# A change to a kernel

A Trainium2 kernel in raw Bass. Each change is traced through the code before it is run; then its result is given, and at the end why.

## The inputs

From the reference program:

~~~python
D_MODEL = 2048
BATCH = 1
SEQ = 256
DEPTH = 2
N_HEADS = 32
HEAD_DIM = 64
SWA_KV_HEADS = 4
SWA_WINDOW = 128
Q_BLOCK = 128
NSA_KV_HEADS = 4
CMP_LEN = 32
CMP_STRIDE = 16
CMP_HIDDEN = 512
SEL_LEN = 64
SEL_TOPK = 16
NSA_WINDOW = 512
D_FF = 5632
CONV_WIDTH = 3
RMS_EPS = 1e-6
MASK_VALUE = -1e30
FORCE_VALUE = 1e30
N_MIXERS = 2
N_SWA_LAYERS = (DEPTH + 1) // 2
N_NSA_LAYERS = DEPTH // 2
SWA_IN = N_HEADS * HEAD_DIM + 2 * SWA_KV_HEADS * HEAD_DIM
NSA_IN = N_HEADS * HEAD_DIM + 6 * NSA_KV_HEADS * HEAD_DIM + 3 * N_HEADS
F32 = jnp.float32
kernel_name = 'hybrid_swa_sink_nsa_convffn'
_drawn_inputs = setup_inputs
def setup_inputs(seed: int = 0) -> dict:
    key = jax.random.key(seed)
    ks = iter(jax.random.split(key, 32))
    def rnd(shape, scale):
        return jax.random.normal(next(ks), shape, jnp.float32) * scale
    HD = N_HEADS * HEAD_DIM
    return {
        'x': rnd((BATCH, SEQ, D_MODEL), 1.0),
        'norm_g': 1.0 + rnd((DEPTH, 4, D_MODEL), 0.02),
        'swa_w_in': rnd((N_SWA_LAYERS, D_MODEL, SWA_IN), D_MODEL ** -0.5),
        'swa_b_in': rnd((N_SWA_LAYERS, SWA_IN), 0.02),
        'swa_sinks': rnd((N_SWA_LAYERS, N_HEADS), 0.5),
        'swa_w_o': rnd((N_SWA_LAYERS, HD, D_MODEL), HD ** -0.5),
        'swa_b_o': rnd((N_SWA_LAYERS, D_MODEL), 0.02),
        'nsa_w_in': rnd((N_NSA_LAYERS, D_MODEL, NSA_IN), D_MODEL ** -0.5),
        'nsa_cmp_pe': rnd((N_NSA_LAYERS, 2, CMP_LEN, HEAD_DIM), 0.1),
        'nsa_cmp_w1': rnd((N_NSA_LAYERS, 2, CMP_LEN * HEAD_DIM, CMP_HIDDEN), (CMP_LEN * HEAD_DIM) ** -0.5),
        'nsa_cmp_b1': rnd((N_NSA_LAYERS, 2, CMP_HIDDEN), 0.02),
        'nsa_cmp_w2': rnd((N_NSA_LAYERS, 2, CMP_HIDDEN, HEAD_DIM), CMP_HIDDEN ** -0.5),
        'nsa_cmp_b2': rnd((N_NSA_LAYERS, 2, HEAD_DIM), 0.02),
        'nsa_w_o': rnd((N_NSA_LAYERS, HD, D_MODEL), HD ** -0.5),
        'ffn_w_gate': rnd((DEPTH, D_MODEL, D_FF), D_MODEL ** -0.5),
        'ffn_w_up': rnd((DEPTH, D_MODEL, D_FF), D_MODEL ** -0.5),
        'ffn_conv_w': rnd((DEPTH, CONV_WIDTH, D_FF), CONV_WIDTH ** -0.5),
        'ffn_conv_b': rnd((DEPTH, D_FF), 0.02),
        'ffn_w_down': rnd((DEPTH, D_FF, D_MODEL), D_FF ** -0.5),
    }
def setup_inputs(seed=0):
    import zlib
    import numpy as np
    out = dict(_drawn_inputs(seed))
    spreads = {}
    factors = {'nsa_cmp_b1': 6.862, 'nsa_cmp_b2': 4.131, 'ffn_conv_b': 3.557}
    for name, (base, spread) in spreads.items():
        noise = np.random.default_rng([zlib.crc32(name.encode()), seed]).standard_normal(out[name].shape)
        drawn = base * np.exp(spread * noise) if base else spread * noise
        out[name] = jnp.asarray(drawn.astype(out[name].dtype))
    for name, factor in factors.items():
        out[name] = (out[name] * factor).astype(out[name].dtype)
    return out
~~~

## The kernel

This version passes the check below. Parts that the changes do not touch are left out, as marked.

~~~python
from contextlib import ExitStack
import numpy as np
import concourse.bass as bass
from concourse import mybir
F32 = mybir.dt.float32
F32R = mybir.dt.float32r
ALU = mybir.AluOpType
ACT = mybir.ActivationFunctionType
P = 128
S = 256
D = 2048
F = 5632
# ... lines 13 to 15 left out
HPG = NH // GROUPS
KT = D // P
FT = F // P
UNIT = 512
UT = UNIT // P
NF = F // UNIT
CK = 2
CW = CK * UNIT
RING = 4
CH = KT // CK
CHF = FT // CK
FC = CK * P
# ... lines 28 to 34 left out
TT = S // P
NP = 16
KV0, Q0, O0, FF0, DN0 = 0, 1, 5, 9, 31
KC1, KS1, KW1, WK1, WV1, Q1, O1, FF1, DN1 = 35, 36, 37, 38, 39, 40, 44, 48, 70
# ... lines 39 to 46 left out
LAG = 2
# ... lines 48 to 53 left out
PAIR_ROWS = 2 * NP
STACK_ROWS = 3 * PAIR_ROWS
STACK_AFTER = {3: (0,), 5: (1,), 7: (2, 3)}
LAST_STACK_BEFORE = {3: (0,), 5: (1,), 7: (2,)}
# ... lines 58 to 74 stand in the diff
    return CH * u + (CHF - CH) * longer
CHUNKS = first_chunk(UNITS)
MIXED_AT = first_chunk(KS1)
def used_up(u, c=CH - 1):
# ... lines 79 to 81 left out
def end_of(u):
    if u in (O0, O1):
        return first_chunk(u) + 14
    if u in (DN0, DN0 + 2, DN1, DN1 + 2):
        return first_chunk(u) + first_done(u)
    return first_chunk(u + 1)
def is_down(u):
    return DN0 <= u < DN0 + 4 or u >= DN1
def down_chunks(u):
    return DOWN_ORDERS[u in (DN0 + 2, DN1 + 2)]
def first_done(u):
    return max(i for i, (k, c) in enumerate(down_chunks(u)) if k == 0) + 1
def fold_at(u, n):
    return down_chunks(u).index((0, FOLDED[n]))
def fold_of(u, i):
    for n in range(FOLDS):
# ... lines 98 to 117 left out
def pair_steps():
    per, slots = len(attention_pairs(0)), CH * UT
    last = (GROUPS - 1) * per
    final = 2 * (per + LAG + 1) - 1
# ... lines 122 to 131 left out
def block_steps():
    unit = CH * UT
# ... lines 134 to 155 left out
def block_pairs(b):
    first = (2 * HPG // 2 + 1) * (b // 4) + 1 + 2 * (b % 4)
# ... lines 158 to 165 left out
def build_program(nc, x, gains, stream, b_in, b_o, sinks, conv, pe, b1, w2, b2k, b2v, w_gates, out):
    with ExitStack() as ctx:
        def sb(name, shape, dt=F32, c=ctx):
            return c.enter_context(nc.sbuf_tensor(name, [P] + shape if isinstance(shape, list) else shape, dt))
        def sem(name):
            return ctx.enter_context(nc.semaphore(name))
        sets = [ctx.enter_context(nc.psum_tensor(f"set{i}", [P, UT, 512], F32)) for i in range(2)]
# ... lines 173 to 177 left out
        whi = sb("whi", [RING, CW], F32R)
        wlo = sb("wlo", [RING, CW], F32R)
# ... lines 180 to 182 left out
        with ExitStack() as c:
            fold_w = sb("fold_w", [4, UNIT], F32, c)
        with ExitStack() as c:
            fold_w_lo = sb("fold_w_lo", [4, UNIT], F32R, c)
# ... lines 187 to 201 left out
        conv_sb = sb("conv_sb", [2, NF, 4 * UT])
# ... lines 203 to 218 left out
        with ExitStack() as c:
            hs = sb("hs", [KT, 2 * S], F32R, c)
        with ExitStack() as c:
            with ExitStack() as c2:
                bo_rows = sb("bo_rows", [D], F32, c2)
            with ExitStack() as c2:
                fold_w_hi = sb("fold_w_hi", [4, UNIT], F32R, c2)
            sb("hold_bo", [D], F32, c)
            gain_rows = sb("gain_rows", [D], F32, c)
# ... lines 228 to 235 stand in the diff
            gate_in = sb("gate_in", [UT, S + 2], F32, c)
            gate = sb("gate", [UT, S], F32, c)
            cw = sb("cw", [UT, 4], F32, c)
# ... lines 239 to 249 stand in the diff
            with ExitStack() as c2:
                xT = sb("xT", [KT, S], F32, c2)
            with ExitStack() as c2:
                os_ = sb("os", [KT, 2 * S], F32R, c2)
            with ExitStack() as c2:
# ... lines 255 to 258 left out
            with ExitStack() as c2:
                qg = sb("qg", [UT, S], F32, c2)
            with ExitStack() as c2:
                block_f = sb("block_f", [KT, GROUPS * NC], F32, c2)
            with ExitStack() as c2:
                z_sb = sb("z_sb", [UNIT], F32, c2)
            sb("hold_q", [UT * S], F32, c)
            with ExitStack() as c2:
                k_raw = sb("k_raw", [2, 2, S], F32, c2)
                v_raw = sb("v_raw", [2, 2, S], F32, c2)
            with ExitStack() as c2:
# ... lines 270 to 275 left out
            with ExitStack() as c2:
# ... lines 277 to 286 left out
            with ExitStack() as c2:
                probs = sb("probs", [2, 2, 2, CAUSAL], F32, c2)
            with ExitStack() as c2:
# ... lines 290 to 299 left out
            with ExitStack() as c2:
                cmp_h = sb("cmp_h", [2, UT, GROUPS * NC], F32, c2)
                w2k_sb = sb("w2k_sb", [UT, P], F32, c2)
                w2v_sb = sb("w2v_sb", [UT, HD], F32, c2)
            with ExitStack() as c2:
                stack_c = sb("stack_c", [UT, S], F32R, c2)
                probs_c = sb("probs_c", [TT, HPG, NP], F32, c2)
# ... lines 307 to 312 stand in the diff
        h_hi_first, h_first = sem("h_hi_first"), sem("h_first")
        half_ready, evacuated = sem("half_ready"), sem("evacuated")
        const_in, late_in, filled = sem("const_in"), sem("late_in"), sem("filled")
        gains_in, rows_in, bo_in = sem("gains_in"), sem("rows_in"), sem("bo_in")
# ... lines 317 to 347 left out
        vc_rep_hi, turned_low = sem("vc_rep_hi"), sem("turned_low")
        v_parted, rows_merged, turned_masked = sem("v_parted"), sem("rows_merged"), sem("turned_masked")
        cmp_made, vc_rep_ready, v_staged, cmp_step = sem("cmp_made"), sem("vc_rep_ready"), sem("v_staged"), sem("cmp_step")
# ... lines 351 to 356 stand in the diff
        passed_dve, passed_pool = sem("passed_dve"), sem("passed_pool")
        out_ready, out_done = sem("out_ready"), sem("out_done")
        diag_part, last_x, out_turned, last_copied = sem("diag_part"), sem("last_x"), sem("out_turned"), sem("last_copied")
# ... lines 360 to 362 left out
        def items_before(layer, g=0):
# ... lines 364 to 417 left out
        def _(sp):
# ... lines 419 to 453 left out
            def fetch_down(u):
                for i, (k, c) in enumerate(down_chunks(u)):
# ... lines 456 to 459 left out
                    else:
                        sp.wait_ge(fold_w_made, 3 * (folds_before(u) + before + 1))
# ... lines 462 to 487 left out
        def _(pool):
# ... lines 489 to 495 left out
            nc.gpsimd.tensor_tensor(fold[:], ident[:, 0:HD], ident[:, HD:P], ALU.add).then_inc(filled, 1)
# ... lines 497 to 499 left out
            def step(ins):
                pool_sem[0] += 1
                ins.then_inc(made, 1)
                pool.wait_ge(made, pool_sem[0])
# ... lines 504 to 513 left out
            def bias_tables(layer):
# ... lines 515 to 522 left out
                if layer == 1:
# ... lines 524 to 545 left out
                    nc.gpsimd.tensor_tensor(own_pair[:], own_pair[:], own_head[:, 4:6], ALU.add).then_inc(cmp_made, 1)
# ... lines 547 to 566 left out
            for layer in range(2):
                if layer == 1:
                    pool.wait_ge(chunk_used, first_chunk(KC1))
                    nc.gpsimd.memset(blocks[0][:, :, :, GROUPS * NC:HD].bitcast(F32), 0.0).then_inc(pads_ready, 1)
                    nc.gpsimd.memset(blocks[1][:, :, :, GROUPS * NC:HD].bitcast(F32), 0.0).then_inc(pads_ready, 1)
                else:
                    pool.wait_ge(chunk_used, 2)
                if layer == 1:
                    pool.wait_ge(chunk_used, MIXED_AT + BLOCK_SPLITS[-1] + 1)
# ... lines 576 to 580 left out
                def normalize(m):
                    i, kind = pair_item(layer, m)
# ... lines 583 to 589 left out
                    for h, s in enumerate(pair_heads(layer, m)):
                        i, kind = attention_items(layer)[s]
                        if kind == "swa":
                            e = probs[:, b % 2, n, h, :]
                            nc.gpsimd.tensor_tensor(e[:, P:S], e[:, P:S], e[:, S:CAUSAL], ALU.add).then_inc(rows_merged, 1)
# ... lines 595 to 611 left out
                def next_bias(m):
# ... lines 613 to 615 left out
                    for h, s in enumerate(pair_heads(layer, m)):
                        i, kind = attention_items(layer)[s]
# ... lines 618 to 621 left out
                        t = bias_c[:].rearrange("p a b n -> p (a b n)") if kind == "cmp" else bias[:, i, :]
# ... lines 623 to 642 left out
                ff = FF0 if layer == 0 else FF1
                pool.wait_ge(chunk_used, first_chunk(ff))
                nc.gpsimd.tensor_copy(cw[:].rearrange("p a b -> p (a b)"), conv_sb[:, layer, 0, :]).then_inc(cw_ready, 1)
                with pool.Fori(1, NF) as f:
# ... lines 647 to 652 stand in the diff
            def chunk(c, last_c, g, slot, u, rhs, width, kt0, at, tile_before=None, spread=0):
                w = width
                for j in range(CK):
                    first, final = c == 0 and j == 0, c == last_c and j == CK - 1
                    r = rhs(kt0 + j)
                    def high(t):
                        cols = slice(j * UNIT + t * P, j * UNIT + (t + 1) * P)
                        return mm(sets[set_of(u)][:, t, 0:2 * w], whi[:, slot, cols], r, start=first, stop=final)
                    def low(t):
                        cols = slice(j * UNIT + t * P, j * UNIT + (t + 1) * P)
                        return mm(sets[set_of(u)][:, t, w:2 * w], wlo[:, slot, cols], r[:, 0:w], start=False, stop=False)
# ... lines 664 to 696 left out
                last.then_inc(chunk_used, 1)
            def unit(u, source, lp=None, width=S, waits=None, tile_before=None, after_chunk=None, spread=0, done=0):
                n = CH
                v = before_in_set(u)
                more_g, more_e = (lp[0] * lp[1], lp[0] * lp[2]) if lp else (0, 0)
                at = None if v is None else more_e + (UT * v + 1)
                for c in range(done, n):
                    g0 = first_chunk(u) + c
                    if waits:
                        waits(c)
                    chunk(c, n - 1, more_g + g0, g0 % RING, u, lambda kt: source[:, kt, :], width, CK * c, at,
                          tile_before, spread)
                    if after_chunk:
                        after_chunk(c)
            def token_chunk(u, k, source, c, g, tile_before=None):
# ... lines 712 to 716 left out
                for m, (j, t, i) in enumerate(turns):
# ... lines 718 to 727 left out
                    final = kt == CK * n - 1 and i == 2
# ... lines 729 to 732 left out
                ins.then_inc(chunk_used, 1)
# ... lines 734 to 738 left out
            def plain_down(u, k, c, g, first, last):
# ... lines 740 to 743 left out
                if first:
                    pe.wait_ge(evacuated, UT * (u - 1))
                pe.wait_ge(lo_ready, g + 1)
                for j, t, i in turns:
                    cols = slice(j * UNIT, (j + 1) * UNIT)
                    part = slice(S * (i == 2) + t * P, S * (i == 2) + (t + 1) * P)
                    w = wlo if i == 1 else whi
                    final = last and j == CK - 1 and i == 2
                    starts = first and j == 0 and i == 0
                    ins = mm(sets[0][:, CK * k + t, :], hid[:, CK * c + j, part], w[:, g % RING, cols], start=starts, stop=final)
                    if final and t == 0:
                        ins.then_inc(y_first, 1)
                ins.then_inc(chunk_used, 1)
            def folded_down(u, n, g):
                q = folds_before(u) + n
                kt = CK * FOLDED[n]
                first, final = n == 0, n == FOLDS - 1
                def product(bank, h_hi, h_lo, w_hi, w_lo, start, stop):
                    mm(bank, h_hi, w_hi, start=start, stop=False)
# ... lines 763 to 769 stand in the diff
                upper, lower = slice(0, UNIT), slice(UNIT, CW)
                if first:
                    pe.wait_ge(evacuated, UT * u)
                    if u in (DN0 + 2, DN1 + 2):
                        pe.wait_ge(shares_summed, 5 * (q // FOLDS))
# ... lines 775 to 782 stand in the diff
                share(2, 0, fold_w_hi[:, 0], fold_w_lo[:, 0]).then_inc(fold_used, 1)
                pe.wait_ge(fold_w_low, 2 * q + 2)
                share(1, 1, fold_w_hi[:, 2], fold_w_lo[:, 2]).then_inc(fold_used, 1)
                product(sets[0][:, 1, :], *tile(1, 1), fold_w_hi[:, 3], fold_w_lo[:, 3], False, False).then_inc(fold_used, 1)
            def add_shares(layer):
                pe.wait_ge(filled, 6)
                pe.wait_ge(share_low, TT * (layer + 1))
                for t in range(TT):
                    for part in (fold_w_hi, fold_w_lo):
                        mm(sets[0][:, CK + t, :], ident_r[:], part[:, t], start=False, stop=False)
            def down_pair(u, layer, between=None):
                order = down_chunks(u)
                held = len(order) - HELD
                for i, (k, c) in enumerate(order):
# ... lines 797 to 799 left out
                    if u in (DN0, DN1):
                        if i == 0:
                            pe.wait_ge(hid_ready, NF * layer + NF - 2)
                        elif c // 2 >= NF - 2:
                            pe.wait_ge(hid_ready, NF * layer + c // 2 + 1)
                    n = fold_of(u, i)
                    if n is None:
                        last = i + 1 in (first_done(u), len(order))
# ... lines 808 to 832 left out
            def last_chunks(u, k, source, held, between):
                for t in range(TT):
                    for m, (g, c) in enumerate(held):
# ... lines 836 to 838 left out
                        for j in range(CK):
# ... lines 840 to 842 left out
                            for i in range(3):
                                part = slice(S * (i == 2) + t * P, S * (i == 2) + (t + 1) * P)
                                w = wlo if i == 1 else whi
                                final = last and j == CK - 1 and i == 2
# ... lines 847 to 850 left out
                        if t == 1:
                            ins.then_inc(chunk_used, 1)
# ... lines 853 to 899 left out
            def first_chunks(n, u):
# ... lines 901 to 931 left out
                last.then_inc(chunk_used, 1)
# ... lines 933 to 941 left out
                last.then_inc(chunk_used, 1)
# ... lines 943 to 990 left out
            def attention(layer, host):
# ... lines 992 to 997 left out
                def scores(m, n):
                    i, kind = pair_item(layer, m)
# ... lines 1000 to 1043 left out
                def outputs(m, n):
                    i, kind = pair_item(layer, m)
# ... lines 1046 to 1108 left out
            def compress_chunk(u, c, g):
# ... lines 1110 to 1121 left out
                ins.then_inc(chunk_used, 1)
# ... lines 1123 to 1194 left out
            for layer in range(2):
                q0, o0, ff, dn = ((Q0, O0, FF0, DN0), (Q1, O1, FF1, DN1))[layer]
                n = 2 * layer
                if layer == 0:
# ... lines 1199 to 1202 left out
                    unit(KV0, hs, waits=h_waits(n))
                else:
                    first_chunks(n, KC1)
                    unit(KC1, hs, waits=h_waits(n), done=CK)
# ... lines 1207 to 1224 left out
                unit(ff, hs, waits=h_waits(n), done=CK)
# ... lines 1226 to 1247 left out
        def _(act):
            A = nc.scalar.activation
            def split(g0, more=0, turn=0):
                slot = g0 % RING
                act.wait_ge(raw_in[slot], turn + 16 * (g0 // RING + 1))
                if g0 >= RING:
                    act.wait_ge(chunk_used, more + (g0 - RING + 1))
                A(whi[:, slot, :], raw[:, slot, :], ACT.Copy).then_inc(hi_ready, 1)
            def loop_terms(lp):
                return (lp[0] * lp[1], lp[0] * (lp[1] // RING * 16), lp[0] * lp[2]) if lp else (0, 0, 0)
            def unit_first_half(u, lp=None, bias_of=None, scale=1.0, width=S, by_tile=False):
                more, _, more_e = loop_terms(lp)
                act.wait_ge(chunk_used, more + (first_chunk(u) + CH))
                st = set_of(u)
                if bias_of is None:
                    if scale == 1.0 and not by_tile:
                        A(half[:, st, :, 0:width], sets[st][:, :, 0:width], ACT.Copy).then_inc(half_ready, UT)
                    else:
                        for t in range(UT):
                            A(half[:, st, t, :], sets[st][:, t, 0:S], ACT.Copy, scale=scale).then_inc(half_ready, 1)
                else:
                    for t in range(UT):
                        A(half[:, st, t, :], sets[st][:, t, 0:S], ACT.Identity, bias=bias_of(t),
                          scale=scale).then_inc(half_ready, 1)
            def unit(u, evac, lp=None, done=RING, after_split=None, norm_next=False):
                more, turn, _ = loop_terms(lp)
                n = CH
                g0 = first_chunk(u)
                for c in range(done, n + (1 if norm_next else RING - 1)):
                    split(g0 + c, more, turn)
                    if after_split:
                        after_split(c)
                evac()
                if not norm_next:
                    split(g0 + n + RING - 1, more, turn)
            def fold_split(u, n):
# ... lines 1284 to 1301 stand in the diff
                split(g + CK + 1)
            def share_split(u):
                act.wait_ge(shares_summed, 5 * (folds_before(u) // FOLDS + 1))
                for t in range(TT):
                    A(fold_w_hi[:, t].rearrange("p (a f) -> p a f", a=CK), y[:, CH - CK:CH, t, :], ACT.Copy).then_inc(share_high, 1)
            def down_pair(u, evacs, norm_next=False):
                g0, n, done = first_chunk(u), len(down_chunks(u)), first_done(u)
                for i in range(RING, fold_at(u, 0)):
                    split(g0 + i)
                for f in range(FOLDS):
                    fold_split(u, f)
                for i in range(fold_at(u, FOLDS - 1) + RING, done + RING):
                    if norm_next and i == done + RING - 1:
# ... lines 1315 to 1317 left out
                for i in range(done + RING, n if u == DN1 + 2 else n + 1 if norm_next else n + RING - 1):
# ... lines 1319 to 1367 left out
            def split_first():
                for j in range(CK):
                    act.wait_ge((raw_first, raw_in[0])[j], 16)
                    A(whi[:, 0, j * UNIT:(j + 1) * UNIT], raw[:, 0, j * UNIT:(j + 1) * UNIT],
                      ACT.Copy).then_inc((hi_first, hi_ready)[j], 1)
# ... lines 1373 to 1413 left out
            def y_evac(u, n, k, tiles=(0, 1)):
                biased = O0 <= u < O0 + 4 or summed_apart(u)
                def evac():
                    for t in tiles:
                        act.wait_ge(y_first if t == 0 else chunk_used, 4 * n + k + 1 if t == 0 else end_of(u))
# ... lines 1419 to 1434 left out
            def attention(layer, host):
# ... lines 1436 to 1439 left out
                def copy_turned(m, h):
                    act.wait_ge(probs_turned, item(layer, m, h) + 1)
                    if pair_item(layer, m)[1] == "cmp":
# ... lines 1443 to 1445 left out
                        A(turned_c[:, 0, :], ps_turned[:, 0:S], ACT.Copy).then_inc(turned_copied, 1)
# ... lines 1447 to 1453 left out
                    A(turned[:, n, h, 0:wide], ps_turned[:, 0:wide], ACT.Copy).then_inc(turned_copied, 1)
                def copy_scores(m):
# ... lines 1456 to 1459 left out
                    A(scored_c[:], ps_scores[0][1][:, 0:S], ACT.Copy).then_inc(cmp_copied, 1)
                def exponents(m, h):
                    g, n = group_pair(layer, m)
                    i, kind = attention_items(layer)[attention_pairs(layer)[n][h]]
# ... lines 1464 to 1478 left out
                def pair_high(m):
# ... lines 1480 to 1482 left out
                    A(os_[:, g * 4 + p, 0:S], ps_o[:, 0:S], ACT.Copy).then_inc(o_hi_ready, 1)
                def twin_high(m):
                    act.wait_ge(o_ready, items_through(layer, m + 1))
                    A(os_[:, m:m + 2, 0:S], ps_o[:].rearrange("p (a s) -> p a s", a=2), ACT.Copy).then_inc(o_hi_ready, 2)
# ... lines 1487 to 1529 left out
            for layer in range(2):
                q0, o0, ff, dn = ((Q0, O0, FF0, DN0), (Q1, O1, FF1, DN1))[layer]
# ... lines 1532 to 1542 left out
                def block_high(n):
                    act.wait_ge(block_built, n + 1)
                    A(blocks[n][:, :, 0, 0:GROUPS * NC], block_f[:], ACT.Copy).then_inc(block_hi, 1)
                def gate_weights_high():
                    act.wait_ge(late_in, 64)
                    A(wg_split[:, :, 0, :], wg_raw[:], ACT.Copy).then_inc(wg_hi, 1)
                def copy_z(n):
                    act.wait_ge(chunk_used, used_up(WK1 + n))
# ... lines 1551 to 1554 left out
                    A(z_sb[:], sets[1][:, 3 * n, :], ACT.Copy).then_inc(z_ready, 1)
                def copy_gates():
                    act.wait_ge(gate_dot, 1)
                    A(gate_t[0:96, :], sets[1][0:96, 1, 0:S], ACT.Copy).then_inc(gate_half, 1)
# ... lines 1559 to 1566 left out
                def copy_values():
                    for w in range(2):
                        act.wait_ge(v_turned, 2 + w)
                        A(v_nat[:, w].rearrange("p a b -> p (a b)"), sets[1][:, 1 - w, :], ACT.Copy).then_inc(v_ready, 1)
                def after_values():
                    if layer == 0:
                        act.wait_ge(v_turned, 1)
                        A(v_nat[:, 0].rearrange("p a b -> p (a b)"), sets[1][:, 0, :], ACT.Copy).then_inc(v_ready, 1)
# ... lines 1575 to 1587 left out
                    A(vc_all[0:GROUPS * NC, :], ps_o[0:GROUPS * NC, 0:HD], ACT.Copy).then_inc(vc_ready, 1)
# ... lines 1589 to 1596 left out
                def copy_repeated():
                    act.wait_ge(vc_rep_done, 1)
                    A(vc_rep[:, 0, :], sets[1][:, 0, 0:GROUPS * HD], ACT.Copy).then_inc(vc_rep_hi, 1)
                def after_split(c):
# ... lines 1601 to 1628 left out
                else:
                    unit(q0, lambda: q_bias(q0), after_split=after_split)
# ... lines 1631 to 1635 left out
                act.wait_ge(chunk_used, first_chunk(o0))
# ... lines 1637 to 1641 left out
                output_pair(o0, [y_evac(o0 + k, n, k) for k in range(2)], attention(layer, GROUPS - 1))
                load_sqrt()
                for k in range(2, 4):
                    unit(o0 + k, y_evac(o0 + k, n, k, (0,) if k == 3 else (0, 1)), norm_next=k == 3)
# ... lines 1646 to 1652 stand in the diff
                    act.wait_ge(conv_step, f * 3 + (3 * NF * layer + 3))
                    A(gate[:], gate[:], ACT.Silu).then_inc(gate_ready, 1)
                    for c in range(CH, CH + RING - 1):
                        split(g0 + c, more, turn)
# ... lines 1657 to 1662 stand in the diff
                    ffn_pair(ff + 2, (f, 2 * CH, 2 * UT), f + 1)
                act.wait_ge(chunk_used, first_chunk(dn))
                act.dma_start(gain_rows[:], rows[n + 1].partition_broadcast(P)).then_inc(rows_in, 16)
                load_sqrt()
# ... lines 1667 to 1669 left out
            def copy_out(t, b, turned):
                act.wait_ge(out_turned, turned)
                A(out_f[:, 4 * b:4 * b + 4, t * P:(t + 1) * P], out_bank(t, b).rearrange("p (a s) -> p a s", s=P),
                  ACT.Copy).then_inc(out_ready, 1)
            for b in range(2):
                copy_out(0, b, b + 1)
            y_evac(DN1 + 3, 3, 3, (1,))()
# ... lines 1677 to 1681 left out
        def _(dve):
            V = nc.vector
            def split(g0, more=0):
                slot = g0 % RING
                dve.wait_ge(hi_ready, more + (g0 + 1))
                V.tensor_tensor(wlo[:, slot, :], raw[:, slot, :], whi[:, slot, :].bitcast(F32),
                                ALU.subtract).then_inc(lo_ready, 1)
            def loop_terms(lp):
                return (lp[0] * lp[1], lp[0] * lp[2]) if lp else (0, 0)
            def unit(u, evac, lp=None, done=RING, after_split=None, norm_next=False):
                more, _ = loop_terms(lp)
                n = CH
                g0 = first_chunk(u)
                for c in range(done, n + (1 if norm_next else RING - 1)):
                    split(g0 + c, more)
                    if after_split:
                        after_split(c)
                evac()
                if not norm_next:
                    split(g0 + n + RING - 1, more)
            def fold_split(u, n):
# ... lines 1703 to 1745 stand in the diff
                split(g + CK + 1)
            def sum_shares(u):
                k = 0 if u in (DN0, DN1) else 2
                done = 5 * (folds_before(u) // FOLDS)
# ... lines 1750 to 1753 left out
                dve.wait_ge(fold_used, 4 * (folds_before(u) + FOLDS))
                V.tensor_copy(part(k, 0), share(0)).then_inc(shares_summed, 1)
                dve.wait_ge(shares_summed, done + 1)
                V.tensor_tensor(part(k + 1, 0), share(1), part(k, 0), ALU.add).then_inc(shares_summed, 1)
                dve.wait_ge(shares_summed, done + 2)
                V.tensor_tensor(part(k, 1), share(3), part(k + 1, 0), ALU.add).then_inc(shares_summed, 1)
                dve.wait_ge(shares_summed, done + 3)
                V.tensor_tensor(part(k + 1, 1), share(2), part(k, 1), ALU.add).then_inc(shares_summed, 1)
                V.tensor_tensor(part(k + 1, 0), share(2), part(k + 1, 0), ALU.add).then_inc(shares_summed, 1)
            def share_split(u):
                for t in range(TT):
                    dve.wait_ge(share_high, TT * (u >= DN1) + t + 1)
                    V.tensor_tensor(fold_w_lo[:, t].rearrange("p (a f) -> p a f", a=CK), y[:, CH - CK:CH, t, :],
                                    fold_w_hi[:, t].bitcast(F32).rearrange("p (a f) -> p a f", a=CK),
                                    ALU.subtract).then_inc(share_low, 1)
            def down_pair(u, evacs, norm_next=False):
                g0, n, done = first_chunk(u), len(down_chunks(u)), first_done(u)
# ... lines 1771 to 1797 left out
            def token_sum(squares, squared, value):
                dve.wait_ge(squared, value)
                V.tensor_reduce(sq_total[:], squares[:], mybir.AxisListType.X, ALU.add).then_inc(total_sq, 1)
# ... lines 1801 to 1807 left out
            def part_of_y(n):
                V.tensor_reduce(y_part[:], sq_y[:, :, 0:3], mybir.AxisListType.X, ALU.add).then_inc(y_part_sum, 1)
                dve.wait_ge(y_part_sum, n + 1)
                V.tensor_scalar(y_part[:], y_part[:], 1.0 / D, EPS, ALU.mult, ALU.add).then_inc(y_part_ready, 1)
# ... lines 1812 to 1815 left out
            def low_of_part(n, gain, c, kt, t):
                k = CK * c + kt
                dve.wait_ge(h_hi_part, part_count(n, c, kt if (c, t) == (0, 1) else 1, t))
                V.scalar_tensor_tensor(hs[:, k, S + t * P:S + (t + 1) * P], turned_part(n, c, kt, t),
                                       g_sb[:, gain, k:k + 1], hs[:, k, t * P:(t + 1) * P].bitcast(F32),
                                       ALU.mult, ALU.subtract).then_inc(h_part, 1)
# ... lines 1822 to 1845 left out
            def split_first():
                for j in range(CK):
                    cols = slice(j * UNIT, (j + 1) * UNIT)
                    dve.wait_ge((hi_first, hi_ready)[j], 1)
                    V.tensor_tensor(wlo[:, 0, cols], raw[:, 0, cols], whi[:, 0, cols].bitcast(F32),
                                    ALU.subtract).then_inc((lo_first, lo_ready)[j], 1)
# ... lines 1852 to 1870 left out
            def after_q0_split(c):
# ... lines 1872 to 1884 left out
                if c == RING + 6:
                    dve.wait_ge(v_ready, 1)
                    V.tensor_tensor(v_nat[:, 0, 1, :], v_nat[:, 0, 1, :], v_nat[:, 0, 0, :], ALU.subtract).then_inc(v_parted, 1)
            def row_of_r(tiles):
                return rnorm[:].unsqueeze(1).to_broadcast([P, tiles, S])
            def bias_y(u, n, k, t):
                if is_down(u):
                    dve.wait_ge(shares_summed, 5 * (2 * (u >= DN1) + k // 2 + 1))
# ... lines 1893 to 1895 left out
                dve.wait_ge(y_first if t == 0 else chunk_used, 4 * n + k + 1 if t == 0 else end_of(u))
                V.tensor_tensor(y[:, CK * k:CK * (k + 1), t, :],
                                sets[0][:, CK * (k % 2) + t, :].rearrange("p (a f) -> p a f", a=CK), bias_row,
                                ALU.add).then_inc(evacuated, CK)
# ... lines 1900 to 1909 left out
            def y_evac(u, n, k):
                def evac():
# ... lines 1912 to 2021 left out
            def attention(layer, host):
# ... lines 2023 to 2026 left out
                def add_bias(m, h):
                    g, n = group_pair(layer, m)
                    i, kind = attention_items(layer)[attention_pairs(layer)[n][h]]
# ... lines 2030 to 2055 left out
                def reciprocals(m):
                    g = group_pair(layer, m)[0]
                    i, kind = pair_item(layer, m)
# ... lines 2059 to 2078 left out
                    if kind == "swa":
                        V.tensor_tensor(total[:, b], sums[:, b], sink_e[:, b], ALU.add).then_inc(total_ready, 2)
# ... lines 2081 to 2084 left out
                def turned_c_low(m):
                    dve.wait_ge(turned_copied, items_through(layer, m))
                    V.tensor_tensor(turned_c[:, 1, :], scored_c[:], turned_c[:, 0, :].bitcast(F32),
                                    ALU.subtract).then_inc(turned_low, 1)
                def pair_low(m):
# ... lines 2090 to 2093 left out
                    V.tensor_tensor(at_pair[:, S:2 * S], ps_o[:, 0:S], at_pair[:, 0:S].bitcast(F32),
                                    ALU.subtract).then_inc(o_read, 1)
                def twin_low(m):
                    dve.wait_ge(o_hi_ready, m + 2)
                    V.tensor_tensor(os_[:, m:m + 2, S:2 * S], ps_o[:].rearrange("p (a s) -> p a s", a=2),
                                    os_[:, m:m + 2, 0:S].bitcast(F32), ALU.subtract).then_inc(o_read, 2)
# ... lines 2100 to 2168 left out
            for layer in range(2):
                q0, o0, ff, dn = ((Q0, O0, FF0, DN0), (Q1, O1, FF1, DN1))[layer]
# ... lines 2171 to 2179 left out
                def block_low(n):
                    dve.wait_ge(block_hi, n + 1)
                    V.tensor_tensor(blocks[n][:, :, 1, 0:GROUPS * NC], block_f[:],
                                    blocks[n][:, :, 0, 0:GROUPS * NC].bitcast(F32), ALU.subtract).then_inc(block_ready, 1)
                def gate_weights_low():
                    dve.wait_ge(wg_hi, 1)
                    V.tensor_tensor(wg_split[:, :, 1, :], wg_raw[:], wg_split[:, :, 0, :].bitcast(F32),
                                    ALU.subtract).then_inc(wg_ready, 1)
                def read_kv(n):
                    dve.wait_ge(chunk_used, used_up((KS1, KW1)[n]))
# ... lines 2190 to 2194 left out
                def sum_gates():
                    dve.wait_ge(gate_half, 1)
                    V.tensor_tensor(gate_t[0:96, :], gate_t[0:96, :], sets[1][0:96, 1, S:2 * S], ALU.add).then_inc(gate_summed, 1)
                    dve.wait_ge(gate_summed, 1)
                    V.tensor_tensor(gate_t[0:96, :], gate_t[0:96, :], rnorm[0:96, :], ALU.mult).then_inc(gate_scaled, 1)
                def invert_gates():
                    dve.wait_ge(gate_exp, 1)
                    V.tensor_scalar(gates[:], gates[:], 1.0, None, ALU.add).then_inc(gate_plus, 1)
                    dve.wait_ge(gate_plus, 1)
                    V.reciprocal(gates[:], gates[:]).then_inc(gates_ready, 1)
                def repeated_low():
                    dve.wait_ge(vc_rep_hi, 1)
                    V.tensor_tensor(vc_rep[:, 1, :], sets[1][:, 0, 0:GROUPS * HD], vc_rep[:, 0, :].bitcast(F32),
                                    ALU.subtract).then_inc(vc_rep_ready, 1)
                def q_evac(u, halves=(0, 1)):
                    g = u - q0
                    for half_unit in halves:
                        if half_unit == 0:
                            dve.wait_ge(q_first, GROUPS * layer + g + 1)
                        else:
                            dve.wait_ge(chunk_used, first_chunk(u) + CH)
# ... lines 2216 to 2251 left out
                else:
                    unit(q0, lambda: q_evac(q0), after_split=after_q0_split)
                for g in range(GROUPS - 1):
                    attention_unit(q0 + 1 + g, lambda half_unit: q_evac(q0 + 1 + g, (half_unit,)), attention(layer, g))
                n = 2 * layer
                output_pair(o0, [y_evac(o0 + k, n, k) for k in range(2)], attention(layer, GROUPS - 1))
# ... lines 2258 to 2263 stand in the diff
                    scaled = f * 2 + 2 * NF * layer
                    def evac():
                        if first:
                            spread_to_rnorm(2 * layer + 1)
# ... lines 2268 to 2274 stand in the diff
                    dve.wait_ge(cw_ready, f + (NF * layer + 1))
                    for t in range(UT):
                        ins = V.tensor_scalar(gate[:, t, :], gate_in[:, t, 2:], cw[:, t, 2:3], cw[:, t, 3:4],
                                              ALU.mult, ALU.add)
                    ins.then_inc(conv_step, 1)
                    g0 = first_chunk(ff + 1)
                    for w in (1, 0):
                        split(g0 + RING + 1 - w, more)
                        dve.wait_ge(conv_step, steps + (2 - w))
                        for t in range(UT):
                            ins = V.scalar_tensor_tensor(gate[:, t, :], gate_in[:, t, w:w + S], cw[:, t, w:w + 1],
                                                         gate[:, t, :], ALU.mult, ALU.add)
# ... lines 2287 to 2291 left out
                    add_halves(ff + 1, lambda t: up[:, t, 2:], lp)
                    split(g0 + CH + RING - 1, more)
                    dve.wait_ge(evacuated, more_e + UT * (ff + 2))
                    V.tensor_tensor(up[:, :, 2:], up[:, :, 2:], row_of_r(UT), ALU.mult).then_inc(ffn_scaled, 1)
                    dve.wait_ge(ffn_scaled, scaled + 2)
                    dve.wait_ge(gate_ready, f + (NF * layer + 1))
                    V.tensor_tensor(gate[:], gate[:], up[:, :, 2:], ALU.mult).then_inc(hid_f, 1)
                    dve.wait_ge(hid_hi, f + (NF * layer + 1))
                    V.tensor_tensor(hid[:, bass.ds(f * UT, UT), S:2 * S], gate[:],
                                    hid[:, bass.ds(f * UT, UT), 0:S].bitcast(F32), ALU.subtract).then_inc(hid_ready, 1)
# ... lines 2302 to 2322 left out
    for layer in range(2):
# ... lines 2324 to 2358 left out
~~~

## The check

Each version is built for the chip and then run in the instruction-level simulator with its race detector on. The run must end, and the outputs must be finite and agree with the reference within bounds. A version can fail by a data race, a semaphore race, a deadlock, NaN or inf, wrong values, a read of memory that it has not written, or a refusal by the build. The simulator fills memory that was never written with NaN and refuses most reads of bytes that still belong to an earlier tile. The race detector takes semaphore waits and drains, with what follows from them, as order. Queue order serves between TensorE's matmuls and transposes, except in the row-tile case below; on another engine it does not order a compute instruction's write after an earlier compute instruction's read, whatever the distance. It also counts as data races, when nothing orders them, two engines on one PSUM bank and 32-partition quadrant, reads included; two matmuls from different row tiles of one tiling mode into one bank and quadrant; and two Pool instructions in which different Q7 cores both read or both write the same 16 partitions, the cores being counted from each operand's start partition. A wait on an engine's compute instruction covers its earlier compute instructions. Most reads of SBUF or PSUM bytes last written under another tensor's name are refused, padding included.

## Change 1, to the kernel above

~~~diff
--- before.py
+++ after.py
@@ -58,17 +58,18 @@
 LAST_STACK_AFTER = {7: (3,)}
 BLOCK_SPLITS = (8, 10, 12, 14)
 FIRST_PRODUCTS = 10
-FOLDED = (4, 7, 10, 13, 16, 19)
-FOLDS = len(FOLDED)
+FOLDS = 9
+FOLDED = tuple(CK * q + 1 for q in range(FOLDS))
+MADE = NF - 1
 PLAIN = [c for c in range(CHF) if c not in FOLDED]
 def down_order(lead):
     order = [(k, c) for k in range(CK) for c in PLAIN[:lead[k]]]
     for q, c in enumerate(FOLDED):
         order += [(0, c), (1, c)]
         if q < FOLDS - 1:
-            order += [(k, PLAIN[lead[k] + 2 * q + m]) for m in range(2) for k in range(CK)]
-    return order + [(k, c) for k in range(CK) for c in PLAIN[lead[k] + 2 * (FOLDS - 1):]]
-DOWN_ORDERS = down_order((5, 3)), down_order((4, 2))
+            order += [(k, PLAIN[lead[k] + q]) for k in range(CK)]
+    return order + [(k, c) for k in range(CK) for c in PLAIN[lead[k] + FOLDS - 1:]]
+DOWN_ORDERS = down_order((4, 2)), down_order((3, 1))
 OUT_PARTS = [(0, 0), (0, 1), (0, 2), (0, 3), (1, 0), (1, 1), (1, 2), (1, 3)]
 def first_chunk(u):
     longer = min(max(u - DN0, 0), 4) + min(max(u - DN1, 0), 4)
@@ -228,8 +229,8 @@
             with ExitStack() as c2:
                 y = sb("y", [CH, TT, FC], F32, c2)
             with ExitStack() as c2:
-                sb("under_hid_sum", [CH // 2, TT, FC], F32, c2)
-                hid_sum = sb("hid_sum", [CK, S], F32, c2)
+                sb("under_sums", [CH // 2, TT, FC], F32, c2)
+                sums_in = sb("sums_in", [2, 2, 4, P], F32R, c2)
         sb("hold_h", [KT * 2 * S], F32R)
         with ExitStack() as c:
             hid = sb("hid", [FT, 2 * S], F32R, c)
@@ -239,11 +240,10 @@
         with ExitStack() as c:
             sb("under_squares", [FT, 2 * S], F32, c)
             unread = sb("unread", [TT, UNIT], F32, c)
-            fold_h_hi = sb("fold_h_hi", [4, P], F32R, c)
-            with ExitStack() as c2:
-                fold_h = sb("fold_h", [4, P], F32, c2)
-            with ExitStack() as c2:
-                fold_h_lo = sb("fold_h_lo", [4, P], F32R, c2)
+        with ExitStack() as c:
+            sb("under_sums_made", [FT - 2, 2 * S], F32, c)
+            sums_both = sb("sums_both", [2, 4, P], F32R, c)
+            sums_hi, sums_lo, sums_f = sums_both[:, 0], sums_both[:, 1], sums_both[:, 1].bitcast(F32)
         with ExitStack() as c:
             out_f = sb("out_f", [KT, S], F32, c)
         with ExitStack() as c:
@@ -307,6 +307,7 @@
                 turned_c = sb("turned_c", [2, S], F32R, c2)
                 scored_c = sb("scored_c", [S], F32, c2)
         rows = nc.dram_tensor("rows", [5, D], F32, kind="Internal").ap()
+        sums_kept = nc.dram_tensor("sums_kept", [2 * MADE, P, 2, 4, P], F32R, kind="Internal").ap()
         raw_in = [sem(f"raw_in{i}") for i in range(RING)]
         hi_ready, lo_ready, chunk_used = sem("hi_ready"), sem("lo_ready"), sem("chunk_used")
         raw_first, hi_first, lo_first = sem("raw_first"), sem("hi_first"), sem("lo_first")
@@ -351,6 +352,8 @@
         stacked = sem("stacked")
         fold_w_made, fold_w_high, fold_w_low = sem("fold_w_made"), sem("fold_w_high"), sem("fold_w_low")
         fold_h_step, fold_h_made, fold_h_high, fold_h_low = sem("fold_h_step"), sem("fold_h_made"), sem("fold_h_high"), sem("fold_h_low")
+        sums_stored = sem("sums_stored")
+        sums_loaded = [sem(f"sums_loaded{i}") for i in range(2)]
         fold_used, shares_summed = sem("fold_used"), sem("shares_summed")
         share_high, share_low = sem("share_high"), sem("share_low")
         summed, ffn_scaled = sem("summed"), sem("ffn_scaled")
@@ -647,6 +650,15 @@
                     pool.wait_ge(conv_step, f * 3 + layer * 3 * NF)
                     nc.gpsimd.tensor_copy(cw[:].rearrange("p a b -> p (a b)"),
                                           conv_sb[:, layer, f, :]).then_inc(cw_ready, 1)
+                    pool.wait_ge(fold_h_low, f + MADE * layer)
+                    pool.dma_start(sums_kept[bass.ds(f + (MADE * layer - 1), 1)].rearrange("o p h a b -> p (o h) a b"),
+                                   sums_both[:]).then_inc(sums_stored, 16)
+                pool.wait_ge(sums_stored, 16 * MADE * (layer + 1))
+                pool.wait_ge(chunk_used, first_chunk(DN1 if layer else DN0))
+                for q in range(2 * FOLDS * layer, 2 * FOLDS * (layer + 1)):
+                    if q % (2 * FOLDS) > 1:
+                        pool.wait_ge(fold_used, 4 * (q - 1))
+                    pool.dma_start(sums_in[:, q % 2], sums_kept[MADE * layer + q % FOLDS]).then_inc(sums_loaded[q % 2], 16)
         @block.tensor
         def _(pe):
             mm = nc.tensor.matmul
@@ -763,7 +775,7 @@
                     mm(bank, h_hi, w_lo, start=False, stop=False)
                     return mm(bank, h_lo, w_hi, start=False, stop=stop)
                 def share(b, i, w_hi, w_lo):
-                    return product(sets[1][:, b, :], fold_h_hi[:, i], fold_h_lo[:, i], w_hi, w_lo, first, final)
+                    return product(sets[1][:, b, :], sums_in[:, q % 2, 0, i], sums_in[:, q % 2, 1, i], w_hi, w_lo, first, final)
                 def tile(j, t):
                     return hid[:, kt + j, t * P:(t + 1) * P], hid[:, kt + j, S + t * P:S + (t + 1) * P]
                 a, b = g % RING, (g + 1) % RING
@@ -775,8 +787,8 @@
                 pe.wait_ge(lo_ready, g + CK)
                 product(sets[1][:, 0, :], *tile(0, 0), whi[:, a, upper], wlo[:, a, upper], first, final)
                 product(sets[0][:, 0, :], *tile(1, 0), whi[:, a, lower], wlo[:, a, lower], False, False)
-                pe.wait_ge(fold_h_low, q + 1)
-                product(sets[0][:, 2, :], fold_h_hi[:, 3], fold_h_lo[:, 3], whi[:, b, lower], wlo[:, b, lower],
+                pe.wait_ge(sums_loaded[q % 2], 16 * (q // 2 + 1))
+                product(sets[0][:, 2, :], sums_in[:, q % 2, 0, 3], sums_in[:, q % 2, 1, 3], whi[:, b, lower], wlo[:, b, lower],
                         False, False).then_inc(chunk_used, CK)
                 pe.wait_ge(fold_w_low, 2 * q + 1)
                 share(3, 2, fold_w_hi[:, 1], fold_w_lo[:, 1]).then_inc(fold_used, 1)
@@ -1284,18 +1296,13 @@
                 q = folds_before(u) + n
                 g = first_chunk(u) + fold_at(u, n)
                 a, b = g % RING, (g + 1) % RING
-                if n > 0:
-                    split(g - CK)
-                    split(g - 1)
-                act.wait_ge(fold_h_made, q + 1)
-                A(fold_h_hi[:], fold_h[:], ACT.Copy).then_inc(fold_h_high, 1)
-                act.wait_ge(fold_w_made, 3 * q + 1)
-                A(fold_w_hi[:, 0:2], fold_w[:, 0:2], ACT.Copy).then_inc(fold_w_high, 1)
                 act.wait_ge(raw_in[a], 16 * (g // RING + 1))
                 act.wait_ge(raw_in[b], 16 * ((g + 1) // RING + 1))
                 act.wait_ge(chunk_used, g - RING + CK)
                 A(whi[:, b, UNIT:CW], raw[:, b, UNIT:CW], ACT.Copy)
                 A(whi[:, a, :], raw[:, a, :], ACT.Copy).then_inc(hi_ready, CK)
+                act.wait_ge(fold_w_made, 3 * q + 1)
+                A(fold_w_hi[:, 0:2], fold_w[:, 0:2], ACT.Copy).then_inc(fold_w_high, 1)
                 act.wait_ge(fold_w_made, 3 * q + 3)
                 A(fold_w_hi[:, 2:4], fold_w[:, 2:4], ACT.Copy).then_inc(fold_w_high, 1)
                 split(g + CK)
@@ -1646,7 +1653,12 @@
                 prenorm(2 * layer + 1, 4 * layer + 2, ff)
                 def ffn_pair(ff, lp, f, first=False):
                     more, turn, _ = loop_terms(lp)
-                    unit(ff, lambda: unit_first_half(ff, lp), lp, done=CH if first else RING)
+                    def sums_high(c):
+                        if c == RING + 4:
+                            act.wait_ge(fold_h_made, f + MADE * layer)
+                            A(sums_hi, sums_f, ACT.Copy).then_inc(fold_h_high, 1)
+                    unit(ff, lambda: unit_first_half(ff, lp), lp, done=CH if first else RING,
+                         after_split=None if first else sums_high)
                     g0 = first_chunk(ff + 1)
                     for c in range(RING, CH):
                         split(g0 + c, more, turn)
@@ -1657,6 +1669,8 @@
                     unit_first_half(ff + 1, lp)
                     split(g0 + CH + RING - 1, more, turn)
                     act.wait_ge(hid_f, f + (NF * layer + 1))
+                    if not first:
+                        act.wait_ge(sums_stored, f * 16 + 16 * MADE * layer)
                     A(hid[:, bass.ds(f * UT, UT), 0:S], gate[:], ACT.Copy).then_inc(hid_hi, 1)
                 ffn_pair(ff, None, 0, True)
                 with act.Fori(0, NF - 1) as f:
@@ -1703,43 +1717,24 @@
                 q = folds_before(u) + n
                 g = first_chunk(u) + fold_at(u, n)
                 a, b = g % RING, (g + 1) % RING
-                kt = CK * FOLDED[n]
-                h11, h21 = hid_sum[:, 0, 0:P], hid_sum[:, 0, P:S]
-                h12, h22 = hid_sum[:, 1, 0:P], hid_sum[:, 1, P:S]
                 w11, w21 = raw[:, a, 0:UNIT], raw[:, a, UNIT:CW]
                 quarters = raw[:, a:a + CK, :].rearrange("p s (j f) -> p (s j) f", j=CK)
                 if q > 0:
-                    dve.wait_ge(fold_h_made, q)
-                V.tensor_tensor(hid_sum[:], hid[:, kt:kt + CK, 0:S].bitcast(F32), hid[:, kt:kt + CK, S:2 * S].bitcast(F32),
-                                ALU.add).then_inc(fold_h_step, 1)
-                if n > 0:
-                    split(g - CK)
-                    split(g - 1)
-                if q > 0:
-                    dve.wait_ge(fold_used, 4 * (q - 1) + 3)
-                dve.wait_ge(fold_h_step, 3 * q + 1)
-                V.tensor_tensor(fold_h[:, 0], h21, h22, ALU.add).then_inc(fold_h_step, 1)
-                V.tensor_tensor(fold_h[:, 2], h11, h21, ALU.subtract)
-                dve.wait_ge(fold_h_step, 3 * q + 2)
-                V.tensor_tensor(fold_h[:, 1], fold_h[:, 0], h11, ALU.subtract).then_inc(fold_h_step, 1)
-                dve.wait_ge(fold_h_step, 3 * q + 3)
-                V.tensor_tensor(fold_h[:, 3], h12, fold_h[:, 1], ALU.subtract).then_inc(fold_h_made, 1)
+                    dve.wait_ge(fold_used, 4 * (q - 1) + 2)
                 dve.wait_ge(raw_in[a], 16 * (g // RING + 1))
                 dve.wait_ge(raw_in[b], 16 * ((g + 1) // RING + 1))
                 V.tensor_tensor(fold_w[:, 0:2], quarters[:, 2:4], quarters[:, 0:3:2], ALU.subtract).then_inc(fold_w_made, 1)
-                dve.wait_ge(fold_h_high, q + 1)
-                V.tensor_tensor(fold_h_lo[:], fold_h[:], fold_h_hi[:].bitcast(F32), ALU.subtract).then_inc(fold_h_low, 1)
                 if q > 0:
                     dve.wait_ge(fold_used, 4 * q)
                 dve.wait_ge(fold_w_made, 3 * q + 1)
                 V.tensor_tensor(fold_w[:, 2], fold_w[:, 1], w11, ALU.add).then_inc(fold_w_made, 1)
                 dve.wait_ge(fold_w_made, 3 * q + 2)
                 V.tensor_tensor(fold_w[:, 3], w21, fold_w[:, 2], ALU.subtract).then_inc(fold_w_made, 1)
-                dve.wait_ge(fold_w_high, 2 * q + 1)
-                V.tensor_tensor(fold_w_lo[:, 0:2], fold_w[:, 0:2], fold_w_hi[:, 0:2].bitcast(F32), ALU.subtract).then_inc(fold_w_low, 1)
                 dve.wait_ge(hi_ready, g + CK)
                 V.tensor_tensor(wlo[:, b, UNIT:CW], raw[:, b, UNIT:CW], whi[:, b, UNIT:CW].bitcast(F32), ALU.subtract)
                 V.tensor_tensor(wlo[:, a, :], raw[:, a, :], whi[:, a, :].bitcast(F32), ALU.subtract).then_inc(lo_ready, CK)
+                dve.wait_ge(fold_w_high, 2 * q + 1)
+                V.tensor_tensor(fold_w_lo[:, 0:2], fold_w[:, 0:2], fold_w_hi[:, 0:2].bitcast(F32), ALU.subtract).then_inc(fold_w_low, 1)
                 dve.wait_ge(fold_w_high, 2 * q + 2)
                 V.tensor_tensor(fold_w_lo[:, 2:4], fold_w[:, 2:4], fold_w_hi[:, 2:4].bitcast(F32), ALU.subtract).then_inc(fold_w_low, 1)
                 split(g + CK)
@@ -2258,6 +2253,24 @@
                 for k in range(2, 4):
                     unit(o0 + k, y_evac(o0 + k, n, k), norm_next=k == 3)
                 norms(n, o0 + 3, 4 * layer + 2, ff)
+                def sum_step(f):
+                    q = f + (MADE * layer - 1)
+                    g11, g21 = gate[:, CK, 0:P], gate[:, CK, P:S]
+                    g12, g22 = gate[:, CK + 1, 0:P], gate[:, CK + 1, P:S]
+                    def step(c):
+                        if c == RING:
+                            V.tensor_tensor(sums_f[:, 0], g21, g22, ALU.add).then_inc(fold_h_step, 1)
+                            V.tensor_tensor(sums_f[:, 2], g11, g21, ALU.subtract)
+                        if c == RING + 1:
+                            dve.wait_ge(fold_h_step, q * 2 + 1)
+                            V.tensor_tensor(sums_f[:, 1], sums_f[:, 0], g11, ALU.subtract).then_inc(fold_h_step, 1)
+                        if c == RING + 2:
+                            dve.wait_ge(fold_h_step, q * 2 + 2)
+                            V.tensor_tensor(sums_f[:, 3], g12, sums_f[:, 1], ALU.subtract).then_inc(fold_h_made, 1)
+                        if c == RING + 5:
+                            dve.wait_ge(fold_h_high, q + 1)
+                            V.tensor_tensor(sums_lo, sums_f, sums_hi.bitcast(F32), ALU.subtract).then_inc(fold_h_low, 1)
+                    return step
                 def ffn_pair(ff, lp, f, first=False):
                     more, more_e = loop_terms(lp)
                     steps = f * 3 + 3 * NF * layer
@@ -2268,7 +2281,7 @@
                             V.memset(gate_in[:, :, 0:2], 0.0).then_inc(cleared, 1)
                             dve.wait_ge(cleared, 1 + layer)
                         add_halves(ff, lambda t: gate_in[:, t, 2:], lp)
-                    unit(ff, evac, lp, done=CH if first else RING)
+                    unit(ff, evac, lp, done=CH if first else RING, after_split=None if first else sum_step(f))
                     dve.wait_ge(evacuated, more_e + UT * (ff + 1))
                     V.tensor_tensor(gate_in[:, :, 2:], gate_in[:, :, 2:], row_of_r(UT), ALU.mult).then_inc(ffn_scaled, 1)
                     dve.wait_ge(ffn_scaled, scaled + 1)
~~~

### Trace

1. Hunks in order.
- Constants: `FOLDS = 9`, `FOLDED = (1,3,...,17)`, `MADE = 10`, new `down_order` and leads.
- `hid_sum` becomes `sums_in` [2,2,4,P], laid over the second half of `y`.
- `fold_h*` go. `sums_both` [2,4,P] comes, after `under_sums_made` [FT-2, 2S].
- DRAM `sums_kept`; semaphores `sums_stored`, `sums_loaded[2]`.
- Pool: a store per FFN trip, then 18 loads per layer.
- PE: shares read `sums_in`, waiting on `sums_loaded`.
- ACT `fold_split` loses two splits and the h copy; its FFN gains `sums_high` and a wait.
- DVE `fold_split` loses the h sums and is reordered; `sum_step` is added.

2. Order of the down chunks. PLAIN is 0,2,...,16,18,19,20,21: 13 chunks. Lead (4,2) gives six plains, folds at 6+4n, two plains between, the last fold at 38,39, then (0,21),(1,19),(1,20),(1,21): 44 chunks. `first_done` is 41. Lead (3,1) gives folds at 4+4n, the last at 36,37, then two and four plains: 44, `first_done` 40. The old tuples also ended at 38 with 41 and at 36 with 40. `first_chunk(DN0)` = 248, DN0+2 = 292 and DN1 = 616 are multiples of 4, so slot a is 2 or 0 and `raw[:, a:a + CK, :]` never wraps. Each k has a plain before its first fold, so `start=False` in the folds follows a started bank.

3. Are all chunks split once? ACT does 4,5 before fold 6 (none for the second pair), each fold ends with `split(g + CK)` and `split(g + CK + 1)`, and the next fold is g+4. After the last, the loop starts at 38+4 = 42. Removing `split(g - CK)` and `split(g - 1)` matches the shorter gap.

4. The slots of fold n now held fold n-1. ACT waits `chunk_used, g - RING + CK` = g-2, which includes the CK increment of fold n-1's third product; later products there use `fold_w` operands only, so `whi` is free. DVE writes `wlo` after `hi_ready, g + CK`, hence after the same point. For `raw`, `fetch_down` waits `fold_w_made, 3 * (folds_before(u) + before + 1)`; the definition of `before` and its companion waits are left out, so this is not judged.

5. `fold_w` and `fold_w_lo` share bytes. Does `fold_used, 4 * (q - 1) + 2` suffice for `fold_w[:, 0:2]`? PE's first two increments are the shares of entries 1 and 0; entries 2 and 3 follow. Writing 2 and 3 waits 4q. The moved `fold_w_lo[:, 0:2]` overwrites entry 1, which the entry-2 op read; that op's increment 3q+2 was waited for. The `[2:4]` lo waits `fold_w_high 2q+2`, which follows made 3q+3. Order is by semaphore in each case.

6. A cycle? DVE fold n waits 4q, PE's end of fold n-1. That needs `fold_w_low` 2q and `lo_ready`, both from DVE's previous call, and the load for q-1. ACT writes `whi` before waiting `fold_w_made 3q+1`, which DVE gives without `hi_ready`. Nothing circular appears.

7. What do the sums contain? In trip f (1..10) `gate` still holds unit f-1's product; `hid_hi` was waited for after it. Tiles 2,3 are hid rows 4(f-1)+2 and +3. Fold n uses `kt = 2*(2n+1)` = 4n+2. Store index f-1+10·layer, load index `MADE * layer + q % FOLDS`: 0..8 twice, then 10..18 twice. Entries are h21+h22, minus h11, h11-h21, h12 minus entry 1, as before. Entry 9 of a layer is stored and never loaded, harmless.

8. Counts in a trip. c runs 4..10. DVE at 4, 5, 6: `fold_h_step` reaches 2q+1, 2q+2, `fold_h_made` q+1 = f + 10·layer. ACT at c=8 waits just that, and then DVE at 9 waits `fold_h_high, q + 1`. DVE's split 9 needs ACT's split 9, which comes after ACT's c=8 copy; that copy needs only DVE's c=6. No deadlock. `gate` is rewritten by the conv op only after c=9, whose wait covers the reading ops.

9. `sums_lo` overwrites `sums_f` in place; ACT's read is closed by `fold_h_high`. Pool stores after `fold_h_low, f + MADE * layer`, which also covers ACT's `sums_hi`. Can trip f+1 overwrite during the store? ACT waits `sums_stored, f * 16 + ...` before `hid_hi`, and DVE waits `hid_hi` before the next trip. So only one store is in flight, and intermediate values of the semaphore are unambiguous.

10. `sums_both` is 1024 elements at hid rows 42,43. Trips 0..9 write rows 0..39. Trip 10 writes rows 40..43, ACT after 160+160·layer, DVE lo after `hid_hi`; all bytes become `hid` again before PE reads them. Some of the other tensors laid at those bytes are left out; by FFN trip 1 the DVE has passed waits on the output units, which consumed the attention.

11. `sums_in` covers y[4:8], and, since bo 2048 + gains 2048 + y 4096 elements equal hs's 8192, hs rows 12..15. The first load waits `chunk_used, first_chunk(DN0)` or DN1: all PE reads of `hs` have ended. The old tensor covered only y[4]; does the first pair touch y[5:8]? `sum_shares` uses k = 0 there and `bias_y` writes y[0:4]. The exact `part` is left out, but `bias_y` waits for pairs by `k // 2`. The second pair's `sum_shares` waits `fold_used, 4 * (folds_before(u) + FOLDS)`, past every read of `sums_in`, and its four named parts rewrite the area under the name `y`.

12. Loads: q=0,1 go at once; load q waits `fold_used, 4 * (q - 1)`, the end of fold q-2, the same buffer. PE waits `16 * (q // 2 + 1)` on the parity semaphore before its first use of it; q=18 wants 160, nine earlier loads on parity 0 plus itself. One load per semaphore is in flight. Layer 0's last load wants 64, met before layer 1's Pool work, which already begins with a wait on KC1's chunks.

13. Legality. Both DMAs go from float32r to float32r; the DMA page makes that a cast, allowed only from Pool, and both are on Pool. Shapes are [P,2,4,P] on each side; `(o h)` merges a size-one dim, whose acceptance by the builder is not shown. DRAM reads come after `sums_stored, 16 * MADE * (layer + 1)`. DVE operands all start at partition 0.

14. Weighing: no printed line is unordered or unwritten. The riskiest new access is the load into `sums_in` over `hs` and `y`, closed by the `chunk_used` wait and by `sum_shares`' `fold_used` wait. What remains are unseen lines: `fetch_down`'s `before` and the bytes beneath `sums_both`. The forecast is a pass.

Verdict before the run: it passes the check (chance of passing: 78 in 100).

### Result

The version passed the check. It also gave the right result on a Trainium2 chip.

## Why change 1 passed

A near version read memory that it had not written, or went out of bounds:

~~~text
RuntimeError: Attempt to read data for sbuf tensor sums_both (id: 59) accessed memory that's potentially conflicting with
  - sums_hi (line 170, 
~~~

From that version to this one:

~~~diff
--- before.py
+++ after.py
@@ -243,11 +243,6 @@
         with ExitStack() as c:
             sb("under_sums_made", [FT - 2, 2 * S], F32, c)
-            with ExitStack() as c2:
-                sums_both = sb("sums_both", [2, 4, P], F32R, c2)
-            sums_hi = sb("sums_hi", [4, P], F32R, c)
-            with ExitStack() as c2:
-                sums_f = sb("sums_f", [4, P], F32, c2)
-            with ExitStack() as c2:
-                sums_lo = sb("sums_lo", [4, P], F32R, c2)
+            sums_both = sb("sums_both", [2, 4, P], F32R, c)
+            sums_hi, sums_lo, sums_f = sums_both[:, 0], sums_both[:, 1], sums_both[:, 1].bitcast(F32)
         with ExitStack() as c:
             out_f = sb("out_f", [KT, S], F32, c)
@@ -1662,5 +1657,5 @@
                         if c == RING + 4:
                             act.wait_ge(fold_h_made, f + MADE * layer)
-                            A(sums_hi[:], sums_f[:], ACT.Copy).then_inc(fold_h_high, 1)
+                            A(sums_hi, sums_f, ACT.Copy).then_inc(fold_h_high, 1)
                     unit(ff, lambda: unit_first_half(ff, lp), lp, done=CH if first else RING,
                          after_split=None if first else sums_high)
@@ -2275,5 +2270,5 @@
                         if c == RING + 5:
                             dve.wait_ge(fold_h_high, q + 1)
-                            V.tensor_tensor(sums_lo[:], sums_f[:], sums_hi[:].bitcast(F32), ALU.subtract).then_inc(fold_h_low, 1)
+                            V.tensor_tensor(sums_lo, sums_f, sums_hi.bitcast(F32), ALU.subtract).then_inc(fold_h_low, 1)
                     return step
                 def ffn_pair(ff, lp, f, first=False):
~~~

The place most easily broken is the store `pool.dma_start(sums_kept[...], sums_both[:])`. It reads 1024 elements per partition that two other engines wrote: ACT the first half, DVE the second. The check refuses most reads of bytes last written under another tensor's name.

Here `sums_hi, sums_lo, sums_f = sums_both[:, 0], sums_both[:, 1], sums_both[:, 1].bitcast(F32)` makes all three views of one tensor. So `A(sums_hi, sums_f, ACT.Copy)` and `V.tensor_tensor(sums_lo, ...)` write `sums_both` itself.

The near version allocated `sums_hi`, `sums_f` and `sums_lo` as separate tensors over the bytes of `sums_both`. Its message names a read of `sums_both` conflicting with `sums_hi`. The store is the only printed read of the whole tensor, so it is likely the instruction meant. The ordering lines are the same in both versions. The deciding rule comes from the check's statement and the message.

Order holds too: Pool waits `fold_h_low, f + MADE * layer`, and ACT waits `sums_stored, f * 16 + 16 * MADE * layer` before `hid_hi`, which DVE awaits before the next trip. The chip result was right for this version; the near version on a chip is not run.

The trace in hindsight. Steps 8 to 10 closed the order around the sums: `fold_h_made` q+1 equals f + 10·layer, one store in flight, rows 42 and 43 rewritten as `hid` in trip 10.

The name under which the stored bytes are written was not asked: step 9 treats `sums_lo` over `sums_f` only as an overwrite in place, and the risk chosen was the load into `sums_in`. The allocation line closes it.

Step 4 rested on `fetch_down`'s left-out waits, step 10 on unseen tensors beneath `sums_both`, step 11 on the left-out `part`, and step 13 on whether the builder accepts `(o h)`. The pass settles these for the check, the `(o h)` merge for the build.

To carry over. When a change writes halves of a buffer separately and then moves the whole with one DMA, check that the halves are views of the tensor the DMA reads, since this check refuses most reads of bytes last written under another tensor's name.
